# A change to a kernel

A Trainium2 kernel in Tile. Each change is traced through the code before it is run; then its result is given, and at the end why.

## The inputs

From the reference program:

~~~python
D_MODEL = 1024
BATCH = 1
SEQ = 512
DEPTH = 1
S5_WIDTH = D_MODEL // 2
S5_GROUP_SIZE = 16
S5_GROUPS = S5_WIDTH // S5_GROUP_SIZE
S5_STATE = 64
S5_DT_MIN = 1e-3
S5_DT_MAX = 1e-1
POOL_WIDTH = D_MODEL // 2
POOL_WINDOWS = (2, 4, 8, 16)
POOL_GROUP_SIZE = POOL_WIDTH // len(POOL_WINDOWS)
ATTN_HEADS = 16
HEAD_DIM = 64
ATTN_WIDTH = ATTN_HEADS * HEAD_DIM
ATTN_PATTERNS = ((128, 1), (512, 4), (2048, 16))
ATTN_BLOCK = 64
N_BRANCHES = 3
IN_WIDTH = S5_WIDTH + POOL_WIDTH + 3 * ATTN_WIDTH + N_BRANCHES * D_MODEL
D_FF = 4 * D_MODEL
NORM_EPS = 1e-6
NEG_INF = -1e30
kernel_name = 'hybrid_s5_pool_dilated_attn_encoder'
_drawn_inputs = setup_inputs
def setup_inputs(seed: int = 0) -> dict:
    key = jax.random.key(seed)
    ks = jax.random.split(key, 24)
    f32 = jnp.float32
    def nrm(k, shape, scale):
        return jax.random.normal(k, shape, f32) * scale
    G, N, P = S5_GROUPS, S5_STATE, S5_GROUP_SIZE
    n_idx = jnp.arange(N, dtype=f32)
    return {
        'x': nrm(ks[0], (BATCH, SEQ, D_MODEL), 1.0),
        'norm_mix': 1.0 + nrm(ks[1], (DEPTH, D_MODEL), 0.02),
        'w_in': nrm(ks[2], (DEPTH, D_MODEL, IN_WIDTH), D_MODEL ** -0.5),
        's5_lam_re': -0.5 + nrm(ks[3], (DEPTH, 2, G, N), 0.01),
        's5_lam_im': math.pi * n_idx + nrm(ks[4], (DEPTH, 2, G, N), 0.01),
        's5_log_dt': jax.random.uniform(ks[5], (DEPTH, 2, G), f32, math.log(S5_DT_MIN), math.log(S5_DT_MAX)),
        's5_b_re': nrm(ks[6], (DEPTH, 2, G, N, P), (2 * P) ** -0.5),
        's5_b_im': nrm(ks[7], (DEPTH, 2, G, N, P), (2 * P) ** -0.5),
        's5_c_re': nrm(ks[8], (DEPTH, 2, G, P, N), N ** -0.5),
        's5_c_im': nrm(ks[9], (DEPTH, 2, G, P, N), N ** -0.5),
        's5_d': nrm(ks[10], (DEPTH, S5_WIDTH), 1.0),
        's5_w_glu': nrm(ks[11], (DEPTH, S5_WIDTH, S5_WIDTH), S5_WIDTH ** -0.5),
        'pool_w': nrm(ks[12], (DEPTH, len(POOL_WINDOWS), POOL_GROUP_SIZE, POOL_GROUP_SIZE), POOL_GROUP_SIZE ** -0.5),
        'pool_scale': 1.0 + nrm(ks[13], (DEPTH, POOL_WIDTH), 0.1),
        'w_branch_s5': nrm(ks[14], (DEPTH, S5_WIDTH, D_MODEL), S5_WIDTH ** -0.5),
        'w_branch_pool': nrm(ks[15], (DEPTH, POOL_WIDTH, D_MODEL), POOL_WIDTH ** -0.5),
        'w_branch_attn': nrm(ks[16], (DEPTH, ATTN_WIDTH, D_MODEL), ATTN_WIDTH ** -0.5),
        'w_out': nrm(ks[17], (DEPTH, D_MODEL, D_MODEL), D_MODEL ** -0.5),
        'norm_mlp': 1.0 + nrm(ks[18], (DEPTH, D_MODEL), 0.02),
        'w_up': nrm(ks[19], (DEPTH, D_MODEL, D_FF), D_MODEL ** -0.5),
        'w_down': nrm(ks[20], (DEPTH, D_FF, D_MODEL), D_FF ** -0.5),
        'norm_final': 1.0 + nrm(ks[21], (D_MODEL,), 0.02),
    }
def setup_inputs(seed=0):
    import zlib
    import numpy as np
    out = dict(_drawn_inputs(seed))
    spreads = {}
    factors = {'norm_mix': 4.517,
     's5_lam_re': 8.0,
     's5_b_re': 3.334,
     's5_b_im': 3.39,
     's5_c_re': 3.368,
     's5_c_im': 3.361,
     'norm_mlp': 3.419,
     'norm_final': 2.757}
    for name, (base, spread) in spreads.items():
        noise = np.random.default_rng([zlib.crc32(name.encode()), seed]).standard_normal(out[name].shape)
        drawn = base * np.exp(spread * noise) if base else spread * noise
        out[name] = jnp.asarray(drawn.astype(out[name].dtype))
    for name, factor in factors.items():
        out[name] = (out[name] * factor).astype(out[name].dtype)
    return out
~~~

## The kernel

This version passes the check below. Parts that the changes do not touch are left out, as marked.

~~~python
from contextlib import ExitStack
import numpy as np
import concourse.bass as bass
import concourse.tile as tile
from concourse import mybir
from concourse._compat import with_exitstack
F32 = mybir.dt.float32
F32R = mybir.dt.float32r
I32 = mybir.dt.int32
AF = mybir.ActivationFunctionType
ALU = mybir.AluOpType
PSUM = bass.MemoryType.PSUM
MUL, ADD, SUB = ALU.mult, ALU.add, ALU.subtract
L = 512
D = 1024
H = 16
DFF = 4096
EPS = 1e-6
MAGIC = 12582912.0
LOG2E = 1.4426950408889634
LN2_HI = 0.693359375
LN2_LO = -2.12194440054690583e-4
TWO_PI_A = 6.28125
TWO_PI_B = 0.0019350051879882812
TWO_PI_C = 3.0199157e-07
INV_2PI = 0.15915494309189535
PI = 3.1415925
GELU_C = 0.7978845608028654
NZ = 42
NRAW = 3
PACE = 0.35
def ap(t, off, dims):
    return bass.AP(t.tensor, t.offset + off, dims)
def part(t):
    return list(t.ap[0])
@with_exitstack
def trunk(ctx: ExitStack, tc: tile.TileContext, a: dict, out, dbg=None):
    nc = tc.nc
    VE, SE, GE, TE, SP = nc.vector, nc.scalar, nc.gpsimd, nc.tensor, nc.sync
    dbg = dbg or {}
    ctx.enter_context(tc.manual_schedule())
    def pool(name, bufs=1, **kw):
        return ctx.enter_context(tc.tile_pool(name=name, bufs=bufs, reuse_waits="tile", **kw))
    def fr(t):
        return t.bitcast(F32)
    def dump(name, t):
        if name in dbg:
            SP.dma_start(out=dbg[name], in_=t)
    const = pool("const")
    gv_p = pool("gv")
    small = pool("small", 24)
    xT_p = pool("xT")
    raw_p = pool("raw", NRAW)
    w_p = pool("w", 2)
    z_p = pool("z", NZ)
    ps_p = pool("ps", 8, space=PSUM)
    def z(dt=F32, n=512):
        t = z_p.tile([128, 512], dt, tag="z", name="z")
        return t if n == 512 else t[:, 0:n]
    def zr():
        return z(F32R)
    def ps():
        return ps_p.tile([128, 512], F32, tag="ps", name="ps")
    def sm(n=1):
        t = small.tile([128, 4], F32, tag="sm", name="sm")
        return t[:, 0:n]
    def raw():
        return raw_p.tile([128, 1024], F32, tag="raw", name="raw")
    def copy(eng, o, i, scale=1.0):
        if eng is SE:
            SE.activation(out=o, in_=i, func=AF.Copy, scale=scale)
        elif scale != 1.0:
            eng.tensor_scalar(out=o, in0=i, scalar1=scale, scalar2=1.0, op0=MUL, op1=MUL)
        else:
            eng.tensor_copy(out=o, in_=i)
    def tt(o, i, j, op, eng=None):
        (eng or VE).tensor_tensor(out=o, in0=i, in1=j, op=op)
    def stt(o, i, s, j, op0, op1):
        VE.scalar_tensor_tensor(out=o, in0=i, scalar=s, in1=j, op0=op0, op1=op1)
    def ts(o, i, s1, s2, op0, op1, eng=None):
        (eng or VE).tensor_scalar(out=o, in0=i, scalar1=s1, scalar2=s2, op0=op0, op1=op1)
    def split(h, l, src, scale=1.0, he=None, le=None):
        copy(he or SE, h, src, scale)
        if scale != 1.0:
            stt(l, src, scale, fr(h), MUL, SUB)
        else:
            tt(l, src, fr(h), SUB, le)
    def mm3(o, wh, wl, xh, xl, first, last):
        TE.matmul(o, wh, xh, start=first, stop=False)
        TE.matmul(o, wh, xl, start=False, stop=False)
        TE.matmul(o, wl, xh, start=False, stop=last)
# ... lines 92 to 94 left out
    def later(n, f):
        clock[1] += 1
        put_off.append((clock[0] + n, clock[1], f))
# ... lines 98 to 111 left out
    def start(gen):
        background.append([clock[0] + 1, gen])
    def finish():
        while background:
            tick()
    def run(qs):
        for q in qs:
            q()
            tick()
# ... lines 121 to 123 left out
    def add_piece(src, kind="w"):
        pieces.append((src, kind))
        return len(pieces) - 1
    def raw_to(i):
        while state["raw"] <= min(i, len(pieces) - 1):
            k = state["raw"]
            src = pieces[k][0]
            A, B = src.shape[1], src.shape[2]
            r = raw()[:, 0:A * B].rearrange("p (a b) -> p a b", a=A)
            SP.dma_start(out=r, in_=src)
            raws[k] = r
            state["raw"] += 1
    def split_ops():
# ... lines 137 to 139 left out
        A, B = src.shape[1], src.shape[2]
        box = {}
        def high():
            r = box["r"] = raws.pop(i)
            if kind == "z":
                box["h"] = [zr() for _ in range(A)]
                box["l"] = [zr() for _ in range(A)]
                for k in range(A):
                    copy(SE, box["h"][k], r[:, k])
            else:
                h = w_p.tile([128, 1024], F32R, tag="wh", name="wh")[:, 0:A * B].rearrange("p (a b) -> p a b", a=A)
                copy(SE, h, r)
                box["h3"] = h
                box["h"] = [h[:, k] for k in range(A)]
        def low():
            r = box["r"]
            if kind == "z":
                for k in range(A):
                    tt(box["l"][k], r[:, k], fr(box["h"][k]), SUB)
            else:
                l = w_p.tile([128, 1024], F32R, tag="wl", name="wl")[:, 0:A * B].rearrange("p (a b) -> p a b", a=A)
                tt(l, r, fr(box["h3"]), SUB)
                box["l"] = [l[:, k] for k in range(A)]
            splits[i] = (box["h"], box["l"])
            raw_to(i + NRAW)
        return high, low
    def split_now(n=1):
        for _ in range(n):
            for f in split_ops():
                f()
    def use(i):
        j = i + 1
        while j < len(pieces) - 1 and pieces[j][1] == "z":
            j += 1
        d = 1
        while state["split"] <= min(j, len(pieces) - 1):
            hi, lo = split_ops()
            later(d, hi)
            later(d + 1, lo)
            d += 3
        return splits[i]
    def cols(w, c0, n=128):
        return w[:, c0:c0 + n].rearrange("(k p) f -> p k f", p=128)
    def rows(w, k0, nk, c0, n=512):
        return w[k0 * 128:(k0 + nk) * 128, c0:c0 + n].rearrange("(k p) f -> p k f", p=128)
    w_in, w_out, w_up, w_down = a["w_in"], a["w_out"], a["w_up"], a["w_down"]
    C_POOL, C_Q, C_K, C_V, C_G = 512, 1024, 2048, 3072, 4096
    P_v = [[add_piece(rows(w_in, k, n, C_V + 512 * hf)) for k, n in (((0, 1), (1, 1)) if hf == 0 else ((0, 2),)) + ((2, 2), (4, 2), (6, 2))]
           for hf in range(2)]
    P_s5 = [add_piece(cols(w_in, 128 * j)) for j in range(3)]
    P_qk = []
    for i in range(8):
        if i == 1:
            P_s5.append(add_piece(cols(w_in, 384)))
        P_qk.append((add_piece(cols(w_in, C_K + 128 * i)), add_piece(cols(w_in, C_Q + 128 * i))))
    P_pool = [add_piece(cols(w_in, C_POOL + 128 * j)) for j in range(4)]
    P_c1 = [(add_piece(cols(w_in, C_G + 2048 + 128 * m)), add_piece(cols(a["w_branch_attn"], 128 * m))) for m in range(8)]
# ... lines 197 to 212 left out
    ident = const.tile([128, 128], F32, name="ident")
    mhalf = const.tile([128, 1], F32, name="mhalf")
    GE.memset(mhalf, -0.5)
    def gvec(name):
        g = gv_p.tile([128, D], F32, tag="g", name="g")
        SP.dma_start(out=g, in_=ap(a[name], 0, [[0, 128], [1, D]]))
        return g
    def to_feature(src, hT, lT, t):
        for q in range(2):
            p = ps()
            p3 = p.rearrange("p (k t) -> p k t", k=4)
            for k in range(4):
                TE.transpose(p3[:, k], src[:, (4 * q + k) * 128:(4 * q + k + 1) * 128], ident)
            o = (slice(None), slice(4 * q, 4 * q + 4), slice(t * 128, t * 128 + 128))
            split(hT[o], lT[o], p3)
    right1 = tc.alloc_tile_pool(name="s5", bufs=1, side="right", reuse_waits="tile")
    prep_p = tc.alloc_tile_pool(name="prep", bufs=1, side="right", reuse_waits="tile")
    XS = right1.tile([128, 64, 2, 2, 16], F32, name="XS")
# ... lines 231 to 233 left out
    gT = const.tile([128, 8], F32, name="gT")
    xT, xg_h, xg_l = {}, {}, {}
    def load_xT(k):
        xT[k] = z()
        SP.dma_start(out=xT[k], in_=a["xT"][128 * k:128 * k + 128, :])
    def split_xT(k):
        h, l = xg_h[k], xg_l[k] = zr(), zr()
        g = gT[:, k:k + 1]
        SE.activation(out=h, in_=xT[k], func=AF.Copy, scale=g)
        stt(l, xT[k], g, fr(h), MUL, SUB)
    warm = const.tile([128, 1], F32, name="warm")
# ... lines 245 to 258 left out
    rows_ss = const.tile([128, 2, 4], F32, name="rows_ss")
    rows_rs = const.tile([128, 4], F32, name="rows_rs")
    R = prep_p.tile([128, 512], F32, name="R")
    ones = prep_p.tile([128, 128], F32, name="ones")
    VE.memset(ones, 1.0)
    xh_ = xT_p.tile([128, 8, L], F32R, tag="h", name="xh")
    xl_ = xT_p.tile([128, 8, L], F32R, tag="l", name="xl")
    xT_h, xT_l = [xh_[:, k] for k in range(8)], [xl_[:, k] for k in range(8)]
    def norm1():
        xs = []
# ... lines 269 to 274 left out
        yield 6
        for i, x in enumerate(xs):
            SE.activation(out=x, in_=x, func=AF.Square, accum_out=rows_ss[:, i % 2, i // 2:i // 2 + 1])
            yield 1
# ... lines 279 to 287 left out
        yield 2
        p = ps()
        for t in range(4):
            o = slice(t * 128, t * 128 + 128)
            TE.transpose(p[:, o], rb[:, o], ident)
        yield 1
        copy(SE, R, p)
        yield 1
        for k in range(8):
            tt(xT[k], xT[k], R, MUL, GE)
            yield 2
            g = gT[:, k:k + 1]
            SE.activation(out=xT_h[k], in_=xT[k], func=AF.Copy, scale=g)
            stt(xT_l[k], xT[k], g, fr(xT_h[k]), MUL, SUB)
    vt = [[None] * 2 for _ in range(4)]
    def v_evac(t, hf, p):
        vt[t][hf] = z()
        SE.activation(out=vt[t][hf], in_=p, func=AF.Copy, scale=rows_rs[:, t:t + 1])
    def tokmajor(P, lhs_h, lhs_l, ahead=None):
        acc = [ps() for _ in range(4)]
        ks = [(pi, i) for pi in P for i in range(pieces[pi][0].shape[1])]
        for k, (pi, i) in enumerate(ks):
            if i == 0:
                hs, ls = use(pi)
            if ahead:
                ahead(k)
            for t in range(4):
                o = slice(t * 128, t * 128 + 128)
                mm3(acc[t], lhs_h[k][:, o], lhs_l[k][:, o], hs[i], ls[i], k == 0, k == len(ks) - 1)
                tick()
        return acc
    def v_ahead(k):
        if k < 6:
            later(1, lambda: split_xT(k + 2))
        if k == 1:
            start(norm1())
    s5c = []
    def s5_prep():
        ops = []
        def rec(cost, f):
            ops.append((cost, f))
        def pause(n):
            ops.append((None, n))
        def ts_(o, i, s1, s2, op0, op1, c=0.2):
            rec(c, lambda: ts(o, i, s1, s2, op0, op1))
        def stt_(o, i, s, j, op0, op1):
            rec(0.22, lambda: stt(o, i, s, j, op0, op1))
        def tt_(o, i, j, op, c=0.22):
            rec(c, lambda: tt(o, i, j, op))
        def cp_(o, i, c=0.2):
            rec(c, lambda: VE.tensor_copy(out=o, in_=i))
        def dma_(o, i):
            rec(0.0, lambda: SP.dma_start(out=o, in_=i))
        def set_(o, v):
            rec(0.1, lambda: VE.memset(o, v))
        lre = prep_p.tile([64, 64], F32, name="lre")
        lim = prep_p.tile([64, 64], F32, name="lim")
        ldt = prep_p.tile([64, 1], F32, name="ldt")
        dma_(lre, a["s5_lam_re"])
        dma_(lim, a["s5_lam_im"])
        dma_(ldt, a["s5_log_dt"])
        pause(8)
        cnt = [0]
        def tl(n=64):
            cnt[0] += 1
            return prep_p.tile([64, n], F32, name=f"sp{cnt[0]}")
        def neg(o, i, c=0.2):
            ts_(o, i, -1.0, 1.0, MUL, MUL, c)
        def rnd(o, i, mul, add=0.0):
            ts_(o, i, mul, add, MUL, ADD)
            ts_(o, o, MAGIC, -MAGIC, ADD, ADD)
        def exp_to(o, x, n):
# ... lines 360 to 368 left out
            ts_(k, k, 127.0, 8388608.0, ADD, MUL)
            ki = prep_p.tile([64, n], I32, name=f"ki{n}")
            cp_(ki, k)
            stt_(o, p, 1.0, ki.bitcast(F32), ADD, MUL)
        dt = tl(1)
        exp_to(dt, ldt, 1)
        xre, th, er, sn, cs = tl(), tl(), tl(), tl(), tl()
        ts_(xre, lre, dt, 1.0, MUL, MUL)
        ts_(th, lim, dt, 1.0, MUL, MUL)
        args = []
        for quarter in (0.0, 0.25):
            k, r = tl(), tl()
            rnd(k, th, INV_2PI, quarter)
            stt_(r, k, -TWO_PI_A, th, MUL, ADD)
            stt_(r, k, -TWO_PI_B, r, MUL, ADD)
            stt_(r, k, -TWO_PI_C, r, MUL, ADD)
            if quarter:
                ts_(r, r, PI / 2, PI, ADD, ALU.min)
            ts_(r, r, PI, -PI, ALU.min, ALU.max)
            args.append(r)
        exp_to(er, xre, 64)
        for o, r in zip((sn, cs), args):
            rec(0.0, lambda o=o, r=r: SE.activation(out=o, in_=r, func=AF.Sin))
        pause(3)
        P = prep_p.tile([64, 9, 2, 64], F32, name="P")
        set_(P[:, 0, 0], 1.0)
        set_(P[:, 0, 1], 0.0)
        tt_(P[:, 1, 0], er, cs, MUL)
        tt_(P[:, 1, 1], er, sn, MUL)
        m2 = prep_p.tile([64, 8, 2, 64], F32, name="m2")
        m3 = prep_p.tile([64, 8, 2, 64], F32, name="m3")
        sg = prep_p.tile([64, 2, 64], F32, name="sg")
        def cmul(dst, e0, n, br, bi, add=True):
            neg(sg[:, 0], bi)
            cp_(sg[:, 1], bi)
            sw = P[:, e0, 1]
            sw = ap(sw, 0, [part(sw), [128, n], [-64, 2], [1, 64]])
            c = 0.1 + 0.14 * n
            tt_(m2[:, :n], sw, ap(sg, 0, [part(sg), [0, n], [64, 2], [1, 64]]), MUL, c)
            tt_(dst, P[:, e0:e0 + n], ap(br, 0, [part(br), [0, n], [0, 2], [1, 64]]), MUL, c)
            if add:
                tt_(dst, dst, m2[:, :n], ADD, c)
        cmul(P[:, 2:3], 1, 1, P[:, 1, 0], P[:, 1, 1])
        cmul(P[:, 3:5], 1, 2, P[:, 2, 0], P[:, 2, 1])
        cmul(P[:, 5:9], 1, 4, P[:, 4, 0], P[:, 4, 1])
        den, t1, t2, fre, fim, am = tl(), tl(), tl(), tl(), tl(), tl()
        tt_(t1, lre, lre, MUL)
        tt_(t2, lim, lim, MUL)
        tt_(t1, t1, t2, ADD)
        rec(0.5, lambda: VE.reciprocal(out=den, in_=t1))
        ts_(am, P[:, 1, 0], -1.0, 1.0, ADD, MUL)
        t3, t4 = tl(), tl()
        tt_(t3, am, lre, MUL)
        tt_(t4, P[:, 1, 1], lim, MUL)
        tt_(t3, t3, t4, ADD)
        tt_(fre, t3, den, MUL)
        tt_(t3, P[:, 1, 1], lre, MUL)
        tt_(t4, am, lim, MUL)
        tt_(t3, t3, t4, SUB)
        tt_(fim, t3, den, MUL)
        Fw = prep_p.tile([64, 8, 2, 64], F32, name="Fw")
        cmul(m3, 1, 8, fre, fim, False)
        tt_(Fw[32:64], m3[32:64], m2[32:64], ADD, 1.1)
        rv = Fw[0:32, 7]
        rv = ap(rv, 0, [part(rv), [-128, 8], [1, 128]])
        tt_(rv, m3[0:32].rearrange("p e r n -> p e (r n)"), m2[0:32].rearrange("p e r n -> p e (r n)"), ADD, 1.1)
        for d in range(2):
            for ri in range(2):
                dma_(ap(Fd, ri * 32768 + d * 2048, [[64, 32], [4096, 8], [1, 64]]), Fw[d * 32:(d + 1) * 32, :, ri])
        pv = m3
        PT = []
        for i in range(2):
            if i == 0:
                cp_(pv[:, :, 0], P[:, 0:8, 0], 0.4)
                neg(pv[:, :, 1], P[:, 0:8, 1], 0.4)
            else:
                neg(pv[:, :, 0], P[:, 0:8, 1], 0.4)
                neg(pv[:, :, 1], P[:, 0:8, 0], 0.4)
            pause(8 - 5 * i)
            box = {}
            def tr(i=i, box=box):
                tp = box["p"] = ps().rearrange("p (e g) -> p e g", e=8)
                for e in range(8):
                    TE.transpose(tp[:, e], pv[:, e].rearrange("p r n -> p (r n)"), ident[0:64, 0:64])
            o = right1.tile([128, 8, 2, 32], F32, name=f"PT{i}")
            def ev(o=o, box=box):
                tp = box["p"]
                VE.tensor_copy(out=o[:, :, 0], in_=tp[:, :, 0:32])
                src = tp[:, 7, 32:64]
                VE.tensor_copy(out=o[:, :, 1], in_=ap(src, 0, [part(src), [-64, 8], [1, 32]]))
            rec(0.0, tr)
            pause(1)
            rec(0.8, ev)
            PT.append(o)
        ff = prep_p.tile([64, 2, 2, 64], F32, name="ff")
        cp_(ff[:, 0, 0], fre)
        cp_(ff[:, 0, 1], fre)
        neg(ff[:, 1, 0], fim)
        cp_(ff[:, 1, 1], fim)
        pause(3)
        box = {}
        fs = prep_p.tile([128, 2, 64], F32, name="fs")
        A8 = right1.tile([128, 2, 2, 2, 16], F32, name="A8")
        Bb = right1.tile([128, 65, 16], F32, name="Bb")
        def tr2():
            tp = box["p"] = ps().rearrange("p (e g) -> p e g", e=8)
            for i in range(2):
                TE.transpose(tp[:, i], ff[:, i].rearrange("p r n -> p (r n)"), ident[0:64, 0:64])
            TE.transpose(tp[:, 2], P[:, 8].rearrange("p r n -> p (r n)"), ident[0:64, 0:64])
        def ev2():
            tp = box["p"]
            VE.tensor_copy(out=fs, in_=tp[:, 0:2])
            for gp in range(2):
                o = slice(gp * 64, gp * 64 + 64)
                for ri in range(2):
                    src = tp[ri * 64:ri * 64 + 64, 2]
                    src = ap(src, gp, [part(src), [32, 2], [2, 16]])
                    if ri == 0:
                        VE.tensor_copy(out=A8[o, 0, 0], in_=src)
                        VE.tensor_copy(out=A8[o, 0, 1], in_=src)
                    else:
                        ts(A8[o, 1, 0], src, -1.0, 1.0, MUL, MUL)
                        VE.tensor_copy(out=A8[o, 1, 1], in_=src)
        rec(0.0, tr2)
        pause(1)
        rec(1.2, ev2)
        set_(Bb[:, 64], 0.0)
        bs = [(z(), z()) for _ in range(2)]
        for dd in range(2):
            for i, (x1, x2) in enumerate((("s5_bn_re", "s5_bn_im"), ("s5_bn_im", "s5_bn_re"))):
                o = slice(i * 64, i * 64 + 64)
                dma_(bs[dd][0][o], a[x1][dd])
                dma_(bs[dd][1][o], a[x2][dd])
        pause(8)
        v3 = lambda t: t.rearrange("p (g q) -> p g q", q=16)
        for dd in range(2):
            b1, b2 = bs[dd]
            def bq(i):
                t = fs[:, i, 32 * dd:32 * dd + 32]
                return ap(t, 0, [part(t), [1, 32], [0, 16]])
            o = Bb[:, 32 * dd:32 * dd + 32]
            tt_(v3(b2), v3(b2), bq(1), MUL, 0.6)
            tt_(o, v3(b1), bq(0), MUL, 0.6)
            tt_(o, o, v3(b2), ADD, 0.6)
        s5c.extend((PT, Bb, A8))
        spent = 0.0
        for cost, f in ops:
            if cost is None:
                spent = 0.0
                yield f
                continue
            f()
            spent += cost
            if spent > PACE:
                spent = 0.0
                yield
    def unit_quanta(pi, hT, lT, done, ks=range(8), sub=None):
        box = {}
        q = []
        n = len(ks)
        def quantum(i):
            if i == 0:
                box["w"] = use(pi)
                box["p"] = ps()
            hs, ls = box["w"]
            wh, wl = hs[i], ls[i]
            if sub is not None:
                wh, wl = wh[:, sub], wl[:, sub]
            mm3(box["p"], wh, wl, hT[ks[i]], lT[ks[i]], i == 0, i == n - 1)
            if i == n - 1:
                done(box["p"])
        return [lambda i=i: quantum(i) for i in range(n)]
    acc0 = tokmajor(P_v[0], xg_h, xg_l, v_ahead)
    for t in range(4):
        later(1 + t, lambda t=t: v_evac(t, 0, acc0[t]))
    start(s5_prep())
    acc = tokmajor(P_v[1], xg_h, xg_l)
    for t in range(4):
        later(1 + t, lambda t=t: v_evac(t, 1, acc[t]))
    def s5_u_done(j):
        def f(up):
            us = z().rearrange("p (s c) -> p s c", s=8)
            copy(SE, us.rearrange("p s c -> p c s"), up.rearrange("p (c s) -> p c s", s=8))
            SP.dma_start(out=Ud[128 * j:128 * j + 128, :], in_=us.rearrange("p s c -> p (s c)"))
        return f
    def load_U(j):
        U = z().rearrange("p (g c) -> p g c", g=8)
        for s in range(8):
            SP.dma_start(
                out=U[16 * s:16 * s + 16],
                in_=ap(Ud, 128 * j * 512 + s * 64, [[512, 16], [16 * 512, 8], [1, 64]]),
            )
        return U
    for j in range(3):
        run(unit_quanta(P_s5[j], xT_h, xT_l, s5_u_done(j)))
    finish()
    PT, Bb, A8 = s5c
    prep_p.release()
    att_p = tc.alloc_tile_pool(name="att", bufs=1, side="right", reuse_waits="tile")
    qst, khh, kll, T_t = {}, {}, {}, {}
    def k_done(i):
        def f(p):
            def part_(b):
                h = 2 * i + b
                u, o = slice(64 * b, 64 * b + 64), slice(64 - 64 * b, 128 - 64 * b)
                kh, kl = khh[h], kll[h] = zr(), zr()
                copy(SE, kh[u], p[u])
                copy(SE, kh[o], p[u])
                later(1, lambda: tt(kl[u], p[u], fr(kh[u]), SUB))
                later(1, lambda: tt(kl[o], p[u], fr(kh[u]), SUB))
            part_(0)
            later(2, lambda: part_(1))
        return f
    def q_done(i):
        def f(p):
            def part_(b):
                h = 2 * i + b
                u, o = slice(64 * b, 64 * b + 64), slice(64 - 64 * b, 128 - 64 * b)
                qs = qst[h] = zr()
                copy(SE, qs[u], p[u], 0.125)
                stt(qs[o], p[u], 0.125, fr(qs[u]), MUL, SUB)
            part_(0)
            later(2, lambda: part_(1))
        return f
    def load_T(h):
        t = att_p.tile([128, 896], F32, tag="T", name="T", bufs=2)
        SP.dma_start(out=t, in_=a["ttab"][h])
        T_t[h] = t
    probs = {}
    mx, den = {}, {}
    def s_quantum(h, t):
        def f():
            if t == 0:
                mx[h], den[h] = sm(4), sm(4)
                probs[h] = []
            p = ps()
            lh = qst[h][:, t * 128:t * 128 + 128]
            TE.matmul(p, lh, khh[h], start=True, stop=False)
            TE.matmul(p, lh, kll[h], start=False, stop=True)
            s = att_p.tile([128, 512], F32, tag="S", name="S", bufs=12)
            o = 384 - 128 * t
            VE.tensor_tensor_reduce(out=s, in0=p, in1=T_t[h][:, o:o + 512], scale=1.0, scalar=-3e38,
                                    op0=ADD, op1=ALU.max, accum_out=mx[h][:, t:t + 1])
            probs[h].append(s)
            nm = sm()
            ts(nm, mx[h][:, t:t + 1], -1.0, 1.0, MUL, MUL)
            def ex():
                SE.activation(out=s, in_=s, func=AF.Exp, bias=nm, accum_out=den[h][:, t:t + 1])
            def norm():
                rd = sm(4)
                VE.reciprocal(out=rd, in_=den[h])
                for i in range(4):
                    ts(probs[h][i], probs[h][i], rd[:, i:i + 1], 1.0, MUL, MUL, GE)
            later(2, ex)
            if t == 3:
                later(4, norm)
        return f
    pts = {}
    evac_i = [0]
    def t_quantum(h, kt):
        def f():
            p = ps()
            for t in range(4):
                TE.transpose(p[:, t * 128:t * 128 + 128], probs[h][t][:, kt * 128:kt * 128 + 128], ident)
            o = z()
            copy(VE if evac_i[0] % 4 == 3 else SE, o, p)
            evac_i[0] += 1
            pts[h, kt] = o
        return f
    yT_h, yT_l = {}, {}
    avp = {}
    def av_quantum(i, kt):
        def f():
            if kt == 0:
                avp[i] = ps()
            for b in range(2):
                h = 2 * i + b
                c = h % 8 * 64
                TE.matmul(avp[i][64 * b:64 * b + 64], vt[kt][h // 8][:, c:c + 64], pts[h, kt],
                          start=kt == 0, stop=kt == 3)
            if kt == 3:
                h, l = yT_h[i], yT_l[i] = zr(), zr()
                copy(SE, h, avp[i])
                later(1, lambda: tt(l, avp[i], fr(h), SUB))
        return f
    def s5_W_load(j, d):
        F, B = [z(), z()], [z(), z()]
        for ri in range(2):
            SP.dma_start(out=F[ri], in_=ap(Fd, ri * 32768 + d * 2048 + j * 512, [[4096, 8], [0, 16], [1, 512]]))
            SP.dma_start(out=B[ri], in_=ap(a[("s5_bq_re", "s5_bq_im")[ri]], (j * 2 + d) * 8192, [[0, 8], [512, 16], [1, 512]]))
        return F, B
    def s5_W(F, B):
        W, t = [z(), z()], z()
        tt(t, F[1], B[1], MUL, GE)
        tt(W[0], F[0], B[0], MUL)
        tt(W[0], W[0], t, SUB)
        t = z()
        tt(t, F[1], B[0], MUL, GE)
        tt(W[1], F[0], B[1], MUL)
        tt(W[1], W[1], t, ADD)
        return W
    def s5_S(j, d, W, U):
        def f():
            p = ps()
            sp = p.rearrange("p (r g c) -> p r g c", r=2, g=4)
            for ri in range(2):
                for gp in range(4):
                    for gpar in range(2):
                        g = 2 * gp + gpar
                        TE.matmul(sp[64 * gpar:64 * gpar + 64, ri, gp], W[ri][:, 64 * g:64 * g + 64], U[:, g],
                                  start=True, stop=True)
            copy(VE, XS[:, :, :, d, 4 * j:4 * j + 4].rearrange("p c r g -> p r g c"), sp)
        return f
    def s5_scan():
        X = XS[:, 0]
        p0 = part(X)
        st = right1.tile([128, 2, 2, 2, 2, 16], F32, name="st")
        def at(c, rev=False):
            dstep = 16 + 64 * (63 - 2 * c)
            if rev:
                return ap(X, c * 64 + 32, [p0, [-32, 2], [dstep, 2], [1, 16]])
            return ap(X, c * 64, [p0, [32, 2], [dstep, 2], [1, 16]])
        def step(i):
            b = i % 2
            tt(st[:, b, 0], at(i - 1), A8[:, 0], MUL, GE)
            tt(st[:, b, 1], at(i - 1, True), A8[:, 1], MUL, GE)
            tt(st[:, b, 0], st[:, b, 0], st[:, b, 1], ADD, GE)
            tt(at(i), at(i), st[:, b, 0], ADD, GE)
# ... lines 697 to 700 left out
    def pool_u_done(g):
        def f(p):
            upool.append(z())
            copy(SE, upool[g], p)
        return f
    ypool_h, ypool_l = {}, {}
    def pool_gen():
        for g in range(4):
            yield from pool_mix(g)
    def pool_mix(g):
        u = pl_p.tile([128, 528], F32, tag="u", name="u", bufs=1)
        VE.memset(u[:, 0:8], 0.0)
        VE.memset(u[:, 520:528], 0.0)
        copy(SE, u[:, 8:520], upool[g])
        yield 2
        cur, n = u, 528
        sh = 1
        for lev in range(g + 1):
            nn = n - sh
            nx = pl_p.tile([128, 528], F32, tag="ua", name="ua", bufs=2)
            tt(nx[:, 0:nn], cur[:, 0:nn], cur[:, sh:sh + nn], ADD)
            cur, n = nx, nn
            sh *= 2
            yield 2
        win = 2 << g
        left, right = win // 2, win // 2 - 1
        s0 = 8 - left
        o = pl_p.tile([128, 512], F32, tag="po", name="po", bufs=1)
        stt(o, cur[:, s0:s0 + 512], 1.0 / win, u[:, 8:520], MUL, SUB)
        yield 2
        for x0, n in ((0, left), (512 - right, right)):
            if n:
                e = pl_p.tile([128, 8], F32, tag="e", name="e", bufs=2)
                e = e[:, 0:n]
                c = 0 if x0 == 0 else 8
                tt(e, cur[:, s0 + x0:s0 + x0 + n], icnt[:, g, c:c + n], MUL)
                tt(o[:, x0:x0 + n], e, u[:, 8 + x0:8 + x0 + n], SUB)
        yield 2
        h, l = zr(), zr()
        split(h, l, o)
        yield 3
        p = ps()
        mm3(p, pw_h[:, g], pw_l[:, g], h, l, True, True)
        yield 1
        y = z()
        ts(y, p, psc[:, g:g + 1], 1.0, MUL, MUL)
        ypool_h[g] = pl_p.tile([128, 512], F32R, name=f"yph{g}")
        ypool_l[g] = pl_p.tile([128, 512], F32R, name=f"ypl{g}")
        yield 2
        split(ypool_h[g], ypool_l[g], y)
    FB, Wt, Ut = {}, {}, {}
    def W_load(b):
        if b < 8:
            if b % 2 == 0:
                Ut[b // 2] = load_U(b // 2)
            FB[b] = s5_W_load(b // 2, b % 2)
    def W_ops(b):
        if b < 8:
            Wt[b] = s5_W(*FB.pop(b))
    def W_mm(b):
        if b < 8:
            s5_S(b // 2, b % 2, Wt.pop(b), Ut[b // 2])()
    def W_gen(b):
        F, B = FB.pop(b)
        W = Wt[b] = [z(), z()]
        t = [z(), z()]
        tt(t[0], F[1], B[1], MUL, GE)
        tt(t[1], F[1], B[0], MUL, GE)
        yield 2
        tt(W[0], F[0], B[0], MUL)
        yield 2
        tt(W[0], W[0], t[0], SUB)
        yield 2
        tt(W[1], F[0], B[1], MUL)
        yield 2
        tt(W[1], W[1], t[1], ADD)
    def W_ops(b):
        if b < 8:
            start(W_gen(b))
    load_T(0)
    load_T(1)
    W_load(0)
    W_load(1)
    run(unit_quanta(P_qk[0][0], xT_h, xT_l, k_done(0)))
    W_ops(0)
    run(unit_quanta(P_qk[0][1], xT_h, xT_l, q_done(0)))
    run(unit_quanta(P_s5[3], xT_h, xT_l, s5_u_done(3)))
    for i in range(9):
        main = []
        if i < 7:
            main += unit_quanta(P_qk[i + 1][0], xT_h, xT_l, k_done(i + 1))
            main += unit_quanta(P_qk[i + 1][1], xT_h, xT_l, q_done(i + 1))
        else:
            for g in (0, 1) if i == 7 else (2, 3):
                main += unit_quanta(P_pool[g], xT_h, xT_l, pool_u_done(g))
        for s in range(8):
            if s % 4 == 0:
                W_load(2 * i + s // 4 + 2)
                W_ops(2 * i + s // 4 + 1)
            if i == 4 and s == 0:
                start(s5_scan())
            if i >= 1:
                if s in (6, 7):
                    av_quantum(i - 1, s - 6)()
                t_quantum(2 * (i - 1) + s // 4, s % 4)()
            if i >= 2 and s < 2:
                av_quantum(i - 2, s + 2)()
            main[2 * s]()
            tick()
            main[2 * s + 1]()
            if i < 8:
                s_quantum(2 * i + s // 4, s % 4)()
                if s in (3, 7) and 2 * i + 2 + s // 4 < H:
                    load_T(2 * i + 2 + s // 4)
            if s in (2, 6):
                W_mm(2 * i + s // 4)
            tick()
    av_quantum(7, 2)()
    av_quantum(7, 3)()
    att_p.release()
    pl_p = tc.alloc_tile_pool(name="pl", bufs=1, side="right", reuse_waits="tile")
    icnt = pl_p.tile([128, 4, 16], F32, name="icnt")
    SP.dma_start(out=icnt, in_=ap(a["icnt"], 0, [[0, 128], [16, 4], [1, 16]]))
    psc = pl_p.tile([128, 4], F32, name="psc")
    SP.dma_start(out=psc, in_=a["pool_scale"])
    pwr = pl_p.tile([128, 4, 128], F32, name="pwr")
    SP.dma_start(out=pwr, in_=a["pool_w"].rearrange("g c d -> c g d"))
    pw_h = pl_p.tile([128, 4, 128], F32R, name="pw_h")
    pw_l = pl_p.tile([128, 4, 128], F32R, name="pw_l")
    split(pw_h, pw_l, pwr)
    start(pool_gen())
    acc = {}
    def gate(pi, hTl):
        box = {}
        def done(p):
            box["th"] = z()
            SE.activation(out=box["th"], in_=p, func=AF.Tanh, scale=0.5)
        return box, unit_quanta(pi, xT_h, xT_l, done)
    def branch_done(box, m, stage):
        def f(p):
            if stage == 0:
                acc[m] = z()
                stt(acc[m], box["th"], 1.0, p, ADD, MUL)
                return
            t = box["th"]
            stt(t, t, 1.0, p, ADD, MUL)
            if stage == 1:
                tt(acc[m], acc[m], t, ADD, GE)
            else:
                tt(acc[m], acc[m], t, ADD)
                h, l = mT_h[m], mT_l[m] = zr(), zr()
                def fin():
                    copy(SE, h, acc[m], 0.5)
                    later(1, lambda: stt(l, acc[m], 0.5, fr(h), MUL, SUB))
                later(1, fin)
        return f
    mT_h, mT_l = {}, {}
    Yv, YT = {}, {}
    Vld = {}
    def V_load(j):
        C = []
        for nm in ("s5_cn_re", "s5_cn_im"):
            c = z(n=256)
            for half in range(2):
                SP.dma_start(out=c[half * 64:half * 64 + 64], in_=a[nm][j])
            C.append(c)
        Vld[j] = (C, load_U(j))
    def s5_V(j):
        VT, M, X2 = {}, {}, {}
        C, U = Vld.pop(j)
        if j < 3:
            V_load(j + 1)
        for d in range(2):
            X2[d] = z().rearrange("p (g c) -> p g c", g=8)
            VE.memset(X2[d][:, :, 0 if d == 0 else 63:1 if d == 0 else 64], 0.0)
            for gq in range(2):
                def pb(i):
                    x = PT[i][:, 0, d, 8 * j + 4 * gq:8 * j + 4 * gq + 1]
                    return ap(x, 0, [part(x), [1, 4], [64, 8], [0, 16]])
                def cb(c):
                    x = c[:, (d * 8 + 4 * gq) * 16:(d * 8 + 4 * gq) * 16 + 1]
                    return ap(x, 0, [part(x), [16, 4], [0, 8], [1, 16]])
# ... lines 883 to 897 left out
        def kq():
            p = ps()
            kp = p.rearrange("p (g d x) -> p g d x", g=2, d=2)
            for gq in range(2):
                for d in range(2):
                    for gi in range(4):
                        dgi = d * 32 + 8 * j + 4 * gq + gi
                        TE.matmul(kp[32 * gi:32 * gi + 32, gq, d], Bb[:, dgi:dgi + 2].rearrange("p g q -> p (g q)"),
                                  VT[d, gq][:, gi], start=True, stop=True)
            Kw = z(n=480).rearrange("p (g x) -> p g x", g=2)
# ... lines 908 to 924 left out
        def yq():
            p = ps()
            yp = p.rearrange("p (g x) -> p g x", g=4)
            for gp in range(4):
# ... lines 929 to 944 left out
    dgs = const.tile([128, 8], F32, name="dgs")
    i16 = const.tile([128, 16], F32, name="i16")
# ... lines 947 to 949 left out
    def s5_yT(b):
        for gpar in range(2):
            YT[2 * b + gpar] = z()
        for th in range(2):
            p = ps()
            tp = p.rearrange("p (t a c) -> p t a c", t=4, a=2)
            for t in range(4):
# ... lines 957 to 983 left out
    def load_glu():
        for kx in range(4):
            r = z()
            SP.dma_start(out=r, in_=a["w_glu"][128 * kx:128 * kx + 128, :])
            glu_w[kx] = r
        yield 6
        for kx in range(4):
            h, l = zr(), zr()
            split(h, l, glu_w[kx])
            glu_w[kx] = (h, l)
            yield 3
    ys_h, ys_l = {}, {}
    def glu(x):
        p = ps()
        o = slice(128 * x, 128 * x + 128)
        for kx in range(4):
            h, l = glu_w[kx]
            mm3(p, h[:, o], l[:, o], Y_h[kx], Y_l[kx], kx == 0, kx == 3)
        def fin():
            t = z()
            SE.activation(out=t, in_=p, func=AF.Tanh, scale=0.25)
            stt(t, t, 1.0, Y2[x], ADD, MUL)
            ys_h[x], ys_l[x] = zr(), zr()
            later(1, lambda: split(ys_h[x], ys_l[x], t, 0.25))
# ... lines 1008 to 1035 left out
    for m in range(8):
        if m == 6:
            V_load(0)
        if m == 7:
            start(s5_script())
        box, qs = gate(P_c1[m][0], None)
        run(qs)
        run(unit_quanta(P_c1[m][1], yT_h, yT_l, branch_done(box, m, 0)))
    for stage, P, yh, yl in ((1, P_c2, ypool_h, ypool_l), (2, P_c3, ys_h, ys_l)):
        for n, (gs, b) in enumerate(P):
            boxes = []
            for pi in gs:
                box, qs = gate(pi, None)
                boxes.append(box)
                run(qs)
            if stage == 2 and n == 0:
                finish()
            for i, m in enumerate((2 * n, 2 * n + 1)):
                run(unit_quanta(b, yh, yl, branch_done(boxes[i], m, stage), ks=range(4), sub=slice(128 * i, 128 * i + 128)))
    pl_p.release()
    right1.release()
    h_p = tc.alloc_tile_pool(name="h", bufs=1, side="right", reuse_waits="tile")
    h_t = [h_p.tile([128, 1024], F32, name=f"h{t}") for t in range(4)]
# ... lines 1059 to 1061 left out
    def add_h(t, hf, p):
        o = h_t[t][:, 512 * hf:512 * hf + 512]
        tt(o, p, o, ADD)
    for _ in range(4):
# ... lines 1066 to 1068 left out
    def add_all(hf, acc):
        for t in range(4):
            later(1 + t, lambda t=t: add_h(t, hf, acc[t]))
    add_all(0, tokmajor(P_wo[0], mh, ml))
    hh_ = xT_p.tile([128, 8, L], F32R, tag="h", name="hh")
    hl_ = xT_p.tile([128, 8, L], F32R, tag="l", name="hl")
    hT_h, hT_l = [hh_[:, k] for k in range(8)], [hl_[:, k] for k in range(8)]
    def tok_inner(P, lh, ll, t, mid=None):
        p = ps()
        o = slice(t * 128, t * 128 + 128)
        for k in range(8):
            hs, ls = splits[P[k // 2]]
            mm3(p, lh[k][:, o], ll[k][:, o], hs[k % 2], ls[k % 2], k == 0, k == 7)
            tick()
            if k == 6 and mid:
                mid()
        return p
    hn_t = {}
    def norm_rows(t, g, o):
        s2 = sm()
        SE.activation(out=o[:, 512:1024], in_=h_t[t][:, 512:1024], func=AF.Square, accum_out=s2)
        ts(s2, s2, ss_t[t], 1.0 / D, ADD, MUL, GE)
        rs = sm()
        tt(rs, s2, mhalf, ALU.pow, GE)
        stt(o, h_t[t], rs, g, MUL, MUL)
    ss_t = {}
    def first_squares(t, o):
        ss_t[t] = sm()
        SE.activation(out=o[:, 0:512], in_=h_t[t][:, 0:512], func=AF.Square, accum_out=ss_t[t])
        ts(ss_t[t], ss_t[t], 1.0, D * EPS, MUL, ADD, GE)
    def hn_tile():
        return h_p.tile([128, 1024], F32, tag="hn", name="hn", bufs=2)
    for t in range(4):
        mid = (lambda: to_feature(hn_t[t - 1], hh_, hl_, t - 1)) if t >= 1 else None
        if t == 2:
            later(0, split_now)
        p = tok_inner(P_wo[1], mh, ml, t, mid)
        hn_t[t] = hn_tile()
        first_squares(t, hn_t[t])
        add_h(t, 1, p)
        norm_rows(t, g_mlp, hn_t[t])
    g_fin = gvec("norm_final")
    def relu2(p, aT_h, aT_l):
        r, h, l = z(), zr(), zr()
        aT_h.append(h)
        aT_l.append(l)
        SE.activation(out=r, in_=p, func=AF.Relu)
        later(1, lambda: tt(r, r, r, MUL))
        later(2, lambda: copy(SE, h, r))
        later(3, lambda: tt(l, r, fr(h), SUB))
    for g in range(4):
        aT_h, aT_l = [], []
        m0 = 0
        if g == 0:
            us = []
            for half in range(2):
                o = slice(256 * half, 256 * half + 256)
                for m in range(2):
                    if half == 0:
                        us.append((splits[P_up[0][0]] if m == 0 else use(P_up[0][1]), ps()))
                    (hs, ls), p = us[m]
                    for k in range(8):
                        mm3(p[:, o], hs[k], ls[k], hT_h[k][:, o], hT_l[k][:, o], k == 0, k == 7)
                        if k % 2 == 1 and half == 1:
                            tick()
                if half == 0:
                    to_feature(hn_t[3], hh_, hl_, 3)
            for m in range(2):
                relu2(us[m][1], aT_h, aT_l)
            m0 = 2
        for m in range(m0, 8):
            run(unit_quanta(P_up[g][m], hT_h, hT_l, lambda p: relu2(p, aT_h, aT_l)))
        add_all(0, tokmajor(P_dn[g][0], aT_h, aT_l))
        if g < 3:
            add_all(1, tokmajor(P_dn[g][1], aT_h, aT_l))
    for t in range(3):
        p = tok_inner(P_dn[3][1], aT_h, aT_l, t)
        o = hn_tile()
        first_squares(t, o)
        add_h(t, 1, p)
        norm_rows(t, g_fin, o)
        SP.dma_start(out=out[t * 128:t * 128 + 128, :], in_=o)
    t, h, o = 3, h_t[3], hn_tile()
    tok = slice(384, 512)
    first_squares(t, o)
    hg = h_p.tile([128, 1024], F32, tag="hn", name="hn", bufs=2)
    tt(hg[:, 0:512], h[:, 0:512], g_fin[:, 0:512], MUL)
    p = ps()
    s2 = sm(2)
    for q in range(2):
        c, hc = slice(256 * q, 256 * q + 256), slice(512 + 256 * q, 768 + 256 * q)
        for k in range(8):
            hs, ls = splits[P_dn[3][1][k // 2]]
            mm3(p[:, c], aT_h[k][:, tok], aT_l[k][:, tok], hs[k % 2][:, c], ls[k % 2][:, c], k == 0, k == 7)
        tt(h[:, hc], p[:, c], h[:, hc], ADD)
        SE.activation(out=o[:, hc], in_=h[:, hc], func=AF.Square, accum_out=s2[:, q:q + 1])
        if q == 0:
            tt(ss_t[t], ss_t[t], s2[:, 0:1], ADD, GE)
            tt(hg[:, hc], h[:, hc], g_fin[:, hc], MUL)
    ts(s2[:, 1:2], s2[:, 1:2], ss_t[t], 1.0 / D, ADD, MUL, GE)
    rs = sm()
    tt(rs, s2[:, 1:2], mhalf, ALU.pow, GE)
    SE.activation(out=o[:, 0:512], in_=hg[:, 0:512], func=AF.Copy, scale=rs)
    SP.dma_start(out=out[tok, 0:512], in_=o[:, 0:512])
    stt(o[:, 768:1024], h[:, 768:1024], rs, g_fin[:, 768:1024], MUL, MUL)
    ts(o[:, 512:768], hg[:, 512:768], rs, 1.0, MUL, MUL)
    SP.dma_start(out=out[tok, 512:1024], in_=o[:, 512:1024])
    h_p.release()
def _layout(inp):
    f = np.ascontiguousarray
    d = {}
    d["x"] = f(inp["x"].reshape(L, D))
    d["xT"] = f(d["x"].T)
    d["norm_mix"] = f(inp["norm_mix"].reshape(8, 128).T)
    d["norm_mlp"] = f(inp["norm_mlp"].reshape(D))
    d["norm_final"] = f(inp["norm_final"])
    for n in ("w_in", "w_branch_pool", "w_branch_attn", "w_out", "w_up", "w_down", "pool_w"):
        d[n] = f(inp[n][0])
    perm = lambda w: f(w.reshape(2, 8, 2, 16, -1).transpose(0, 2, 1, 3, 4).reshape(512, -1))
    d["w_branch_s5"] = perm(inp["w_branch_s5"][0])
    wg = perm(inp["s5_w_glu"][0])
    d["w_glu"] = f(perm(f(wg.T)).T)
    d["pool_scale"] = f(inp["pool_scale"][0].reshape(4, 128).T)
    d["s5_lam_re"] = f(inp["s5_lam_re"].reshape(64, 64))
    d["s5_lam_im"] = f(inp["s5_lam_im"].reshape(64, 64))
    d["s5_log_dt"] = f(inp["s5_log_dt"].reshape(64, 1))
    for c in ("re", "im"):
        b = inp["s5_b_" + c][0]
        d["s5_bn_" + c] = f(b.transpose(0, 2, 1, 3).reshape(2, 64, 512))
        d["s5_bq_" + c] = f(b.reshape(2, 4, 8, 64, 16).transpose(1, 0, 4, 2, 3).reshape(4, 2, 16, 512))
        cc = inp["s5_c_" + c][0]
        d["s5_cn_" + c] = f(cc.reshape(2, 4, 8, 16, 64).transpose(1, 4, 0, 2, 3).reshape(4, 64, 256))
    dq = np.zeros((4, 32, 8), np.float32)
    dq[:, :16] = inp["s5_d"][0].reshape(4, 2, 4, 16).transpose(2, 3, 0, 1).reshape(4, 16, 8)
    d["s5_dq"] = f(dq.reshape(128, 8))
    d["ident"] = np.eye(128, dtype=np.float32)
    i16 = np.zeros((4, 32, 16), np.float32)
    i16[:, :16] = np.eye(16, dtype=np.float32)
    d["ident16"] = f(i16.reshape(128, 16))
    dist = np.arange(896)[None, :] - 384 - np.arange(128)[:, None]
    ad = np.abs(dist)
    c = (ad <= 64).astype(np.int64) + ((ad % 4 == 0) & (ad <= 256)) + (ad % 16 == 0)
    lnc = np.where(c > 0, np.log(np.maximum(c, 1)), -1e30)
    slopes = np.exp2(-8.0 * np.arange(1, H + 1) / H)
    d["ttab"] = f((lnc[None] - slopes[:, None, None] * ad[None]).astype(np.float32))
    ic = np.ones((4, 16), np.float64)
    t = np.arange(L)
    for g in range(4):
        win = 2 << g
        left, right = win // 2, win // 2 - 1
        cnt = np.minimum(t + right + 1, L) - np.maximum(t - left, 0)
        ic[g, 0:left] = 1.0 / cnt[0:left]
        if right:
            ic[g, 8:8 + right] = 1.0 / cnt[L - right:]
    d["icnt"] = f(ic.astype(np.float32))
    return d
def kernel(**inputs):
    import concourse.bacc as _bacc
    from concourse.bass_utils import run_bass_kernel_spmd as _run
    lay = _layout({k: np.asarray(v) for k, v in inputs.items()})
    nc = _bacc.Bacc("TRN2", target_bir_lowering=False, num_devices=1)
    arrays, aps = {}, {}
    for name, arr in lay.items():
        arrays[f"in_{name}_dram"] = arr
        aps[name] = nc.dram_tensor(f"in_{name}_dram", arr.shape, mybir.dt.from_np(arr.dtype), kind="ExternalInput").ap()
    o = nc.dram_tensor("out_0_dram", (L, D), F32, kind="ExternalOutput").ap()
    with tile.TileContext(nc) as tc:
        trunk(tc, aps, o)
    r = _run(nc, [arrays], core_ids=[0])
    return r.results[0]["out_0_dram"].reshape(1, L, D)
~~~

## The check

Each version is built for the chip and then run in the instruction-level simulator with its race detector on. The run must end, and the outputs must be finite and agree with the reference within bounds. A version can fail by a data race, a semaphore race, a deadlock, NaN or inf, wrong values, a read of memory that it has not written, or a refusal by the build. The simulator fills memory that was never written with NaN and refuses most reads of bytes that still belong to an earlier tile. Tile gives a tile its slot at its first write; tiles of one tag take their slots in the order in which the code first writes them, while other ready work may be reordered; a deadlock over slots is found when the kernel is built.

## Change 1, to the kernel above

~~~diff
--- before.py
+++ after.py
@@ -444,7 +444,7 @@
             else:
                 neg(pv[:, :, 0], P[:, 0:8, 1], 0.4)
                 neg(pv[:, :, 1], P[:, 0:8, 0], 0.4)
-            pause(8 - 5 * i)
+            pause(16 - 10 * i)
             box = {}
             def tr(i=i, box=box):
                 tp = box["p"] = ps().rearrange("p (e g) -> p e g", e=8)
@@ -465,7 +465,13 @@
         cp_(ff[:, 0, 1], fre)
         neg(ff[:, 1, 0], fim)
         cp_(ff[:, 1, 1], fim)
-        pause(3)
+        bs = [(z(), z()) for _ in range(2)]
+        for dd in range(2):
+            for i, (x1, x2) in enumerate((("s5_bn_re", "s5_bn_im"), ("s5_bn_im", "s5_bn_re"))):
+                o = slice(i * 64, i * 64 + 64)
+                dma_(bs[dd][0][o], a[x1][dd])
+                dma_(bs[dd][1][o], a[x2][dd])
+        pause(6)
         box = {}
         fs = prep_p.tile([128, 2, 64], F32, name="fs")
         A8 = right1.tile([128, 2, 2, 2, 16], F32, name="A8")
@@ -493,13 +499,6 @@
         pause(1)
         rec(1.2, ev2)
         set_(Bb[:, 64], 0.0)
-        bs = [(z(), z()) for _ in range(2)]
-        for dd in range(2):
-            for i, (x1, x2) in enumerate((("s5_bn_re", "s5_bn_im"), ("s5_bn_im", "s5_bn_re"))):
-                o = slice(i * 64, i * 64 + 64)
-                dma_(bs[dd][0][o], a[x1][dd])
-                dma_(bs[dd][1][o], a[x2][dd])
-        pause(8)
         v3 = lambda t: t.rearrange("p (g q) -> p g q", q=16)
         for dd in range(2):
             b1, b2 = bs[dd]
@@ -561,10 +560,6 @@
         return U
     for j in range(3):
         run(unit_quanta(P_s5[j], xT_h, xT_l, s5_u_done(j)))
-    finish()
-    PT, Bb, A8 = s5c
-    prep_p.release()
-    att_p = tc.alloc_tile_pool(name="att", bufs=1, side="right", reuse_waits="tile")
     qst, khh, kll, T_t = {}, {}, {}, {}
     def k_done(i):
         def f(p):
@@ -777,14 +772,20 @@
     def W_ops(b):
         if b < 8:
             start(W_gen(b))
+    run(unit_quanta(P_qk[0][0], xT_h, xT_l, k_done(0)))
+    run(unit_quanta(P_qk[0][1], xT_h, xT_l, q_done(0)))
+    finish()
+    PT, Bb, A8 = s5c
+    prep_p.release()
+    att_p = tc.alloc_tile_pool(name="att", bufs=1, side="right", reuse_waits="tile")
     load_T(0)
     load_T(1)
     W_load(0)
     W_load(1)
-    run(unit_quanta(P_qk[0][0], xT_h, xT_l, k_done(0)))
+    qs = unit_quanta(P_s5[3], xT_h, xT_l, s5_u_done(3))
+    run(qs[:4])
     W_ops(0)
-    run(unit_quanta(P_qk[0][1], xT_h, xT_l, q_done(0)))
-    run(unit_quanta(P_s5[3], xT_h, xT_l, s5_u_done(3)))
+    run(qs[4:])
     for i in range(9):
         main = []
         if i < 7:
@@ -1151,11 +1152,11 @@
     t, h, o = 3, h_t[3], hn_tile()
     tok = slice(384, 512)
     first_squares(t, o)
-    hg = h_p.tile([128, 1024], F32, tag="hn", name="hn", bufs=2)
+    hg = xT_p.tile([128, 8, L], F32, tag="h", name="hg").rearrange("p a b -> p (a b)")[:, 0:768]
     tt(hg[:, 0:512], h[:, 0:512], g_fin[:, 0:512], MUL)
-    p = ps()
     s2 = sm(2)
     for q in range(2):
+        p = ps()
         c, hc = slice(256 * q, 256 * q + 256), slice(512 + 256 * q, 768 + 256 * q)
         for k in range(8):
             hs, ls = splits[P_dn[3][1][k // 2]]
~~~

### Trace

1. Hunks in order.
- H1: the pause before `tr` goes from 8 and 3 ticks to 16 and 6. It touches the order of `ps()` takes.
- H2/H3: four `bs` tiles (tag z) and eight DMAs move ahead of `tr2`. `pause(3)` becomes 6 and `pause(8)` is removed.
- H4/H5: `finish()`, `prep_p.release()`, the `att_p` allocation, `load_T` and `W_load(0/1)` move behind the two `P_qk[0]` units. `W_ops(0)` moves to the middle of `P_s5[3]`. It touches tag z (42 slots), wh/wl and Fd.
- H6: `hg` moves from tag hn to `xT_p` tag h, F32, columns 0:768. `p = ps()` is taken once per q.

The bodies of tick, the head of split_ops and parts of norm1 are left out and are not guessed at.

2. H1. `pause` only appends `(None, n)` and the generator yields n. The order inside `ops` is unchanged: writes of `pv`, then `tr`, then `ev`. For i=1 the `neg(pv...)` writes follow `tr(0)` in code order. Each bank from `tr` is freed by `ev` one tick later. `tokmajor` takes four banks at a time, four more can wait for `v_evac`, and `tr` takes one; `norm1` and each `unit_quanta` unit take one too. If `tr` needs a ninth slot, it waits on a `v_evac` issued earlier in code, which needs the earlier matmuls and `rows_rs`. Longer pauses move `tr` further behind those evacuations.

3. H2/H3, names. The moved loop rebinds `i` and `o` before `ev2` is defined. `tr2` and `ev2` set `i`, `o` and `src` as their own locals. `ev(o=o, box=box)` binds by default argument. `dma_(o, i)` captures its own parameters. No closure picks up a wrong value.

4. H2/H3, data. `bs[dd][0]` gets partitions 0:64 from bn_re (i=0) and 64:128 from bn_im (i=1); `bs[dd][1]` gets the swapped pair. Each source is [64, 512], so all four tiles are fully written. The reads `tt_(v3(b2), v3(b2), bq(1), ...)` come later in `ops`. Removing `pause(8)` removes ticks only; the DMA-to-VectorE wait comes from Tile's tracking of the `bs` tiles.

5. H5, weight order. Pieces are numbered: P_v 0..8, P_s5[0..2] 9..11, k0 12, q0 13, P_s5[3] 14, k1 15. Before the change the use order was 12, 13, 14, 15, and it remains so. `use(12)` schedules the split of 13 one and two ticks later, and eight ticks pass before `use(13)`. With `bufs=2`, wh of piece 14 reuses the slot of 12, whose matmuls are all issued by then.

6. H5, `att_p`. `load_T` and `s_quantum` look up `att_p` when called, and both are called after the new assignment. `k_done` and `q_done` use only `zr()`. The right side still goes: `prep_p` released, then `att_p` allocated. `PT, Bb, A8` are unpacked after `finish()`, and `s5c.extend` runs at the generator's first step.

7. H5, deferred K/Q parts. `k_done(0)` fires at the last quantum of k0; `part_(1)` runs 2 ticks later and its `tt` 3 ticks later, inside the q0 run. `q_done(0)` `part_(1)` runs within `finish()` or the `P_s5[3]` ticks. `s_quantum(0,0)` comes after those eight ticks, so khh, kll and qst for heads 0 and 1 exist.

8. H5, `W_gen(0)`. Does it finish before `W_mm(0)` pops `Wt[0]`? Its yields are 2, 2, 2, 2, so the last `tt(W[1], W[1], t[1], ADD)` falls about 9 ticks after `start`. Ticks available: `run(qs[4:])` gives 4, s=0 gives 2, s=1 gives 2, s=2 gives 1 before `W_mm`, total 9. If the last add came after the matmuls in code order, `W[1]` would lack a term and give wrong values. The printed `start` sets the first step at `clock[0] + 1`. In the loop, `W_ops(1)` at s=0 is consumed by `W_mm(1)` at s=6, after 13 ticks. For `W_ops(0)`: steps at +1, +3, +5, +7, +9 if `yield 2` resumes two ticks later. The step at +9 runs in the tick after `main[4]()` at s=2, which precedes `W_mm(0)`. The margin is zero, and it closes under that reading. The resume arithmetic sits in the unprinted tick; if it is measured from the scheduled clock, as `start` suggests, the count holds.

9. H5, Fd and Ud reads. `W_load(0)` still follows `finish()`, so the `Fd` stores are issued first. `load_U(0)` follows the Ud store of j=0. `load_U(3)` is at b=6, i=2, after `s5_u_done(3)`.

10. H5, z ring. Slots are given at first write, and a slot is free once its tile's readers finish. Live around `W_load(1)`: vt 8, khh/kll 4, qst 2, U 1, F/B 8 = 23. `W_gen(0)` adds 4 and `us` 1, giving 28 of 42. During prep, `bs` (4) lives earlier, beside xT 8, xg 16, vt up to 8: 36, plus `us` 1 or 2. The xg tiles die once `tokmajor(P_v[1])` ends, about 32 ticks after prep starts, while `bs` is written after the long VectorE chain and pauses 8, 3, 16, 1, 6, 1. The count stays below 42. The loop's peak is unchanged in content.

11. H6, `hg` slot. Tag h has one slot of 8·512·4 = 16384 bytes, the same size in F32. Its holder `hh_` is last read by the up-projection matmuls of g=3, issued before `P_dn[3]`. The first write `tt(hg[:, 0:512], ...)` therefore waits only on earlier work. `hg` is never a matmul operand, so F32 is legal for VectorE and ScalarE. The rearrange `p a b -> p (a b)` is contiguous.

12. H6, coverage. Writes: 0:512, and `hg[:, hc]` for q=0, which is 512:768. Reads: `hg[:, 0:512]` and `hg[:, 512:768]`. For q=1, hc=768:1024 is not applied to `hg`; the output there uses `h` and `g_fin`. Every read byte is written under the name `hg`.

13. H6, hn ring. With `hg` gone, tag hn holds o0, o1, o2, o3 in two slots; o3 waits on the store of o1, which is issued earlier.

14. H6, PSUM. q=0 writes columns 0:256 of one tile, q=1 columns 256:512 of another. Each group opens with `start=first` at k=0; the Trainium skill's page "PSUM — Partial Sum Buffer" states that this clears the written bits of the bank, so the first matmul overwrites. Each `tt(h[:, hc], p[:, c], ...)` reads only the written columns, with one PSUM input. The groups no longer share a bank.

15. Weighing. No step yields a fault that is certain. The riskiest access is `W_mm(0)` reading `W[1]` at exactly the ninth tick; the `tick()` after `main[2 * s]()` at s=2 closes it, and an off-by-one would give wrong values. Next is z pressure, counted under 42. The forecast is a pass.

Verdict before the run: it passes the check (chance of passing: 77 in 100).

### Result

The version passed the check.

## Why change 1 passed

A near version produced NaN or inf:

~~~text
NonfiniteError: Fd_94 has 65536 nan elements, 100%
~~~

From that version to this one:

~~~diff
--- before.py
+++ after.py
@@ -773,8 +773,5 @@
         if b < 8:
             start(W_gen(b))
-    W_load(0)
-    W_load(1)
     run(unit_quanta(P_qk[0][0], xT_h, xT_l, k_done(0)))
-    W_ops(0)
     run(unit_quanta(P_qk[0][1], xT_h, xT_l, q_done(0)))
     finish()
@@ -784,5 +781,10 @@
     load_T(0)
     load_T(1)
-    run(unit_quanta(P_s5[3], xT_h, xT_l, s5_u_done(3)))
+    W_load(0)
+    W_load(1)
+    qs = unit_quanta(P_s5[3], xT_h, xT_l, s5_u_done(3))
+    run(qs[:4])
+    W_ops(0)
+    run(qs[4:])
     for i in range(9):
         main = []
~~~

The most fragile place is the read of the DRAM scratch `Fd`. Four stores in `s5_prep`, `dma_(ap(Fd, ri * 32768 + d * 2048, ...), Fw[...])`, each write 32·8·64 = 16384 elements, 65536 in all. They are only recorded in `ops` and are issued as ticks advance the background generator. `s5_W_load` reads `Fd` into `F[ri]`. Tile draws dependencies from the order in which the code issues accesses, so a load issued before its store gets no wait on it.

The deciding rule comes from the code: `finish()` ticks `while background`, so every store is issued before the lines that follow it. In this version, as in the original kernel, `W_load(0)` and `W_load(1)` stand after `finish()`.

The near version called both ahead of the `P_qk[0]` units and ahead of `finish()`, 32 + 24 = 56 ticks after `start(s5_prep())`. Its message, "Fd_94 has 65536 nan elements, 100%", shows all that the failing load read unwritten: the store that it needed had not landed. The message names no instruction; the reader is likely the first `F[ri]` load of `W_load(0)`. On a chip that load would likely fetch stale DRAM bytes (not run). The simulator pass settles nothing about the chip.

The trace in hindsight. Step 9 decided it: `W_load(0)` still follows `finish()`, so the `Fd` stores are issued first. The piece numbers, the 9 and 13 ticks, and the z counts 23, 28 and 36 recount the same. Step 15 ranked the `W_gen(0)` margin as the riskiest place, while the near version broke at `Fd`. Step 8 rested on a guess about the left-out `tick`; steps 5 and 7 also lean on `tick`, step 5 on the head of `split_ops`, and steps 2 and 10 on the timing of the partly left-out `norm1`. The pass settles, for the simulator, that the last `W[1]` add precedes `W_mm(0)` and that the z and ps slots build without deadlock.

To carry over. When main-line work is moved ahead of a `finish()` that drains a background generator, check that every load of scratch DRAM written by that generator is still issued after the drain. Tile orders a load only behind stores that the code has already issued.
